# A change to a kernel

A Trainium2 kernel in raw Bass. Each change is traced through the code before it is run; then its result is given, and at the end why.

## The inputs

From the reference program:

~~~python
D_MODEL = 1024
BATCH = 1
SEQ = 256
DEPTH = 2
CHUNK = 64
EPS = 1e-6
F_MIN = 1e-6
DKA = 128
HA = D_MODEL // DKA
WA = HA * DKA
HB = 8
DKB = D_MODEL // HB
DVB = 2 * DKB
WB_QK = HB * DKB
WB_V = HB * DVB
ROPE_BASE = 10000.0
RET_GN_EPS = 1e-5
NC = 64
HC = D_MODEL // NC
WC = HC * NC
W_LORA = 64
A_LORA = 64
RWKV_GN_EPS = 64e-5
C_SHIFT = 3 * WC + 2 * W_LORA + 2 * A_LORA
IN_SIZES = (WA, WA, WA, WA, WA,
            WB_QK, WB_QK, WB_V, WB_V,
            C_SHIFT, WC,
            3 * D_MODEL)
IN_OFFSETS = tuple(int(v) for v in np.cumsum(IN_SIZES)[:-1])
N_IN = int(sum(IN_SIZES))
_first_inputs = first_inputs
_narrow_inputs = first_inputs
N_A_LAYERS = DEPTH // 2
N_B_LAYERS = DEPTH - N_A_LAYERS
D_FF = 2816
FFN_HALF = 0.5
MEM_TOKENS = 256
MEM_HEADS = 4
MEM_HEAD_DIM = 64
MEM_WIDTH = MEM_HEADS * MEM_HEAD_DIM
MIX_WIDTH = D_MODEL - MEM_WIDTH
CONV_CH = MIX_WIDTH
CONV_WIDTH = 3
MLA_HEADS = 6
QK_NOPE_DIM = 128
QK_ROPE_DIM = 64
V_HEAD_DIM = 128
Q_BLOCK = 128
def setup_inputs(seed=0):
    out = dict(first_inputs(seed))
    for name, value in second_inputs(seed + 1).items():
        if name != "x":
            out[name + "_2"] = value
    return out
def setup_inputs(seed=0):
    import zlib
    import numpy as np
    out = dict(_drawn_inputs(seed))
    spreads = {}
    factors = {'norm_g_2': 4.346,
     'mem_norm_g_2': 34.793,
     'g_mem_q_2': 42.979,
     'g_mem_k_2': 36.833,
     'g_q_lora_2': 36.054,
     'g_q_nope_2': 39.042,
     'g_q_rope_2': 63.225,
     'kv_norm_g_2': 36.483,
     'g_ckv_2': 45.263,
     'g_k_nope_2': 44.891,
     'g_k_rope_2': 57.421}
    for name, (base, spread) in spreads.items():
        noise = np.random.default_rng([zlib.crc32(name.encode()), seed]).standard_normal(out[name].shape)
        drawn = base * np.exp(spread * noise) if base else spread * noise
        out[name] = __import__('jax').numpy.asarray(drawn.astype(out[name].dtype))
    for name, factor in factors.items():
        out[name] = (out[name] * factor).astype(out[name].dtype)
    return out
~~~

## The kernel

This version passes the check below. Parts that the changes do not touch are left out, as marked.

~~~python
import math
from contextlib import ExitStack
import numpy as np
import concourse.bass as bass
from concourse import mybir
F32 = mybir.dt.float32
U32 = mybir.dt.uint32
I32 = mybir.dt.int32
ALU = mybir.AluOpType
ACT = mybir.ActivationFunctionType
AX = mybir.AxisListType
P = 128
D = 1024
T = 256
TT = T // P
KT = D // P
DEPTH = 2
HB = 8
DKA = 128
DVB = 256
# ... lines 21 to 24 left out
MIX = 768
MLA_H = 6
QR = 64
QLORA = 384
KVLORA = 256
MEM_H, MEM_D = 4, 64
EPS = 1e-6
# ... lines 32 to 57 left out
    cols, at = {}, 0
# ... lines 59 to 105 left out
    half = DKA // 2
# ... lines 107 to 126 left out
class Queue:
    def __init__(self, name, sem):
        self.name, self.sem, self.items = name, sem, []
        self.last = None
        self.before_next = []
        self.clock = 0.0
    def wait(self, *steps):
        self.before_next += [w for w in steps if w is not None]
    def do(self, fn, *after, chain=False):
# ... lines 136 to 138 left out
        if chain and self.last is not None:
            waits.append(self.last)
        step = Step(self)
        self.items.append((fn, waits, step))
        self.last = step
# ... lines 144 to 146 left out
    def dma(self, fn, sem_value, *after):
        def start(e):
            fn(e).then_inc(sem_value[0], 16)
        self.do(start, *after)
        return sem_value
    def count(self):
        for _, waits, _ in self.items:
# ... lines 154 to 158 left out
        for _, _, step in self.items:
# ... lines 160 to 177 left out
        self.base, self.size, self.at = base, size, base
class Stream:
    def __init__(self, part, tasks, before):
        self.part, self.tasks, self.before = part, list(tasks), before
# ... lines 182 to 186 left out
class Program:
    def __init__(self, nc, ctx, t):
        self.nc, self.ctx, self.t = nc, ctx, t
        def sb(name, n, dt=F32):
            return ctx.enter_context(nc.sbuf_tensor(name, [P, n], dt))
        def sem(name):
            return ctx.enter_context(nc.semaphore(name))
        self.sem = sem
        self.pe, self.dve, self.act, self.pool, self.sp = (
            Queue(n, sem(f"{n}_done")) for n in ("pe", "dve", "act", "pool", "sp"))
# ... lines 197 to 201 left out
        self.yT = sb("y_features", 2 * KT * T)
# ... lines 203 to 210 left out
        self.banks = [ctx.enter_context(nc.psum_tensor(f"bank{i}", [P, 512], F32)) for i in range(8)]
# ... lines 212 to 218 left out
    def ends(self):
        return [self.pe.last, self.dve.last, self.act.last, self.pool.last]
    def take(self, *shape):
        n = int(np.prod(shape))
        p = self.part
        assert p.at + n <= p.base + p.size, (p.at, n, p.base, p.size)
        a = self.arena_t[:, p.at:p.at + n]
        p.at += n
        return _view(a, shape)
    def bank(self):
        i = self.unused_banks.pop(0)
        return i, self.banks[i][:, :], self.bank_free[i]
    def release(self, i, *steps):
        self.bank_free[i] = list(steps)
        self.unused_banks.append(i)
    def const(self, name):
        o, n = CF[name]
        return self.cf[:, o:o + n]
# ... lines 237 to 239 left out
    def col(self, name, i=0):
        o = VC[name] + i
        return self.vec[:, o:o + 1]
    def load(self, dst, src, *after):
        s = self.sem(f"load{self.n_misc}")
        self.n_misc += 1
        return self.sp.dma(lambda e: e.dma_start(dst, src), (s, 16), *after)
    def weights(self, tensor, offset, kt, n):
        i = self.unused_slots.pop(0)
        self.slot_uses[i] += 1
        w = kt * n
        dst = self.ring[:, i * SLOT:i * SLOT + w]
        src = tensor[offset:offset + P * w].rearrange("(p f) -> p f", p=P)
        loaded = self.sp.dma(lambda e: e.dma_start(dst, src), (self.slot_sem[i], 16 * self.slot_uses[i]),
                             self.slot_reader[i])
        return i, dst.rearrange("p (k n) -> p k n", k=kt), loaded
# ... lines 256 to 258 left out
    def mm(self, out, lhsT, rhs, start, stop, *after):
        return self.pe.do(lambda e: e.matmul(out, lhsT, rhs, start=start, stop=stop, skip_group_check=True), *after)
    def transpose(self, out, in_, *after):
        eye = self.const("eye")
        return self.pe.do(lambda e: e.transpose(out, in_, eye), *after)
    def tt(self, q, out, a, b, op, *after):
        return q.do(lambda e: e.tensor_tensor(out, a, b, op), *after, chain=True)
    def ts(self, q, out, a, s1, op0, s2=None, op1=None, after=()):
        if op1 is None:
            return q.do(lambda e: e.tensor_scalar(out, a, s1, None, op0), *after, chain=True)
        return q.do(lambda e: e.tensor_scalar(out, a, s1, s2, op0, op1), *after, chain=True)
    def stt(self, out, a, s, b, op0, op1, *after):
        return self.dve.do(lambda e: e.scalar_tensor_tensor(out, a, s, b, op0, op1), *after, chain=True)
# ... lines 272 to 275 left out
    def activation(self, out, in_, func, *after, bias=None, scale=1.0, accum=None):
        kw = {}
        if bias is not None:
            kw["bias"] = bias
        if accum is not None:
            kw["accum_out"] = accum
        return self.act.do(lambda e: e.activation(out, in_, func, scale=scale, **kw), *after, chain=True)
# ... lines 283 to 285 left out
    def copy(self, q, out, in_, *after):
        if q is self.act:
            return q.do(lambda e: e.copy(out, in_), *after, chain=True)
        return q.do(lambda e: e.tensor_copy(out, in_), *after, chain=True)
    def memset(self, q, out, v, *after):
        return q.do(lambda e: e.memset(out, v), *after, chain=True)
    def rstd(self, out, in_, scale, eps, *after):
        s = self.ts(self.dve, out, in_, scale, ALU.mult, eps, ALU.add, after=after)
        r = self.activation(out, out, ACT.Sqrt, s)
        return self.dve.do(lambda e: e.reciprocal(out, out), r, chain=True)
def scratch_task(g, before):
    g.dve.wait(*before)
    g.act.wait(*before)
    g.pool.wait(*before)
def stage(g):
    g.part = Part(0, g.arena_size)
    g.scratch_free = g.ends()
    scratch_task(g, g.scratch_free)
def side_by_side(g, *streams):
    base, live = 0, []
    for size, tasks in streams:
        live.append(Stream(Part(base, size), tasks, g.ends()))
        base += size
    assert base <= g.arena_size, base
    while live:
        st = min(live, key=lambda st: max(g.pe.clock, st.ready_at))
        g.part = st.part
        if st.pieces is None:
            st.part.at = st.part.base
            st.pieces = st.tasks.pop(0)(st.before)
        try:
            st.ready_at = expected_start(next(st.pieces))
        except StopIteration as end:
            st.before, st.pieces, st.ready_at = end.value, None, 0.0
            if not st.tasks:
                live.remove(st)
def _view(a, shape):
    if len(shape) == 1:
        return a
# ... lines 325 to 356 stand in the diff
    for k0 in range(0, n_tiles, 2):
        b, bank, free = g.bank()
        ks = range(k0, min(k0 + 2, n_tiles))
        for j, k in enumerate(ks):
            for t in range(TT):
                tr = g.transpose(bank[:, j * T + t * P:j * T + (t + 1) * P], tile(k, t), free, ready)
        for j, k in enumerate(ks):
            done = g.ts(g.dve, out[:, k, :], bank[:, j * T:(j + 1) * T], g.col(gain, k), ALU.mult,
                        after=(tr, out_free))
        g.release(b, done)
    return done
def project_features(g, weight, x, x_ready, n_tiles, evacuate, kt=KT, c0=0, done=True):
    slot, w, loaded = weight
    for k0 in range(0, n_tiles, 2):
        b, bank, free = g.bank()
        m = min(2, n_tiles - k0)
        for j in range(m):
            for k in range(kt):
                c = c0 + (k0 + j) * P
                last = g.mm(bank[:, j * T:(j + 1) * T], w[:, k, c:c + P], x[:, k, :], k == 0, k == kt - 1,
                            free, loaded, x_ready)
                if k % 4 == 3 and (j, k) != (m - 1, kt - 1):
                    yield None
        if k0 + 2 >= n_tiles and done:
# ... lines 381 to 383 left out
def project_tokens(g, weight, x, x_ready, n, evacuate, kt=KT, c0=0, done=True):
    slot, w, loaded = weight
    for t in range(TT):
        b, bank, free = g.bank()
        for k in range(kt):
            last = g.mm(bank[:, 0:n], x[:, k, t * P:(t + 1) * P], w[:, k, c0:c0 + n], k == 0, k == kt - 1,
# ... lines 390 to 397 left out
    for _ in gen:
# ... lines 399 to 418 left out
class Layer:
    def __init__(self, g, l):
        self.g, self.l = g, l
        self.off, at = {}, 0
        for name, _, n in w_in_chunks():
            self.off[name] = (at, n)
            at += P * KT * n
    def w(self, name):
        at, n = self.off[name]
        return self.g.weights(self.g.t[f"w_in{self.l}"], at, KT, n)
def rwkv_codes(g, ly, h_ready):
    drain(shifted(g, ly, ly.w("codes"), 24, 2, g.codes, h_ready))
    return g.activation(g.codes[:, 0, :], g.codes[:, 0, :], ACT.Tanh, g.shift_done)
def shifted(g, ly, weight, tile0, n_tiles, out, h_ready, c0=0, done=True):
    l = ly.l
    def evacuate(b, bank, k0, last):
        m = bank.shape[1]
        for j in range(m):
            k = tile0 + k0 + j
            s = g.activation(out[:, k0 + j, :], bank[:, j, :], ACT.Copy, last, g.mu_ready,
                             scale=g.mu_rest[:, k:k + 1])
# ... lines 440 to 446 left out
    yield from project_features(g, weight, g.hT3, h_ready, n_tiles, evacuate, c0=c0, done=done)
def rwkv_quarter(g, ly, qt, h_ready, scratch_free):
    scratch_task(g, scratch_free)
    l, dve, pool, act = ly.l, g.dve, g.pool, g.act
    NT, NH = 2, 4
# ... lines 452 to 476 left out
    for t in range(TT):
        b, bank, free = g.bank()
        for n in range(NT):
            tr = g.transpose(bank[:, n * P:(n + 1) * P], v[:, n, t * P:(t + 1) * P], free, v_ready)
# ... lines 481 to 484 left out
    sq = g.tt(dve, ex, kk, kk, ALU.mult)
    yield sq
    for n0 in range(0, NT, 2):
        b, bank, free = g.bank()
        bank = bank.rearrange("p (j t) -> p j t", j=2)
# ... lines 490 to 494 left out
    for d in range(2):
        scores_read = pe_end
        for code, lora, loaded, bias, out in ((0, lora_w, lw, f"w0{d}{l}", sig), (1, lora_a, la, f"a0{d}{l}", a)):
# ... lines 498 to 549 left out
        for step, c in enumerate((0, 1) if d == 0 else (1, 0)):
# ... lines 551 to 553 left out
            xs = g.copy(dve, xT, g.const("eye").unsqueeze(1).to_broadcast([P, NH, P]))
            for h in range(NH):
                n, rows = h // 2, slice(64 * (h % 2), 64 * (h % 2) + 64)
                b, bank, free = g.bank()
                pair = kr[rows, n, c, :, :].rearrange("p s t -> p (s t)")
# ... lines 559 to 661 left out
    for n0 in range(0, NT, 2):
        b, bank, free = g.bank()
        bank = bank.rearrange("p (j t) -> p j t", j=2)
# ... lines 665 to 686 left out
    yT = g.y_of[branch]
    for n0 in range(0, n_tiles, 2):
        b, bank, free = g.bank()
# ... lines 690 to 703 left out
        g.y_ready[branch] = g.tt(dve, y, y, gate[:, n0:n0 + 2, :], ALU.mult)
        yield None
    return [tr, g.y_ready[branch]]
def hgrn_quarter(g, ly, qt, h_ready, scratch_free):
    scratch_task(g, scratch_free)
    l, dve, pool, act = ly.l, g.dve, g.pool, g.act
    NH = 2
# ... lines 711 to 714 left out
    at = g.take(TT, NH, P)
    cross = g.take(TT, NH, P)
    o = _view(bf.rearrange("p n t -> p (n t)"), (TT, NH * P))
    ss = g.take(TT * NH)
    totf, totb = g.take(NH * TT), g.take(NH * TT)
    done = {}
# ... lines 721 to 724 left out
    q_ready = done["q"]
    for d, (name, key, b_) in enumerate((("a_ff", kf, bf), ("a_fb", kb, bb))):
        def f_evacuate(b, bank, k0, last, d=d, key=key, b_=b_):
# ... lines 728 to 751 left out
        for src, dst, w in ((bf, k_, lf), (bb, tmp, lb)):
# ... lines 753 to 796 left out
    both = k_
    s = g.tt(dve, both, kf, kb, ALU.add)
    yield s
    b, bank, free = g.bank()
# ... lines 801 to 805 left out
    s_ = g.copy(act, at, bk, m)
    g.release(b, s_)
    diag = s_
    yield m
    for level in (P,) + LEVELS:
        ready = yield from scaled(level, m)
        yield ready
        b, bank, free = g.bank()
# ... lines 814 to 828 left out
        b, bank, free = g.bank()
# ... lines 830 to 836 left out
    sq = q_.rearrange("p n t -> p (n t)").rearrange("p (h v) -> p h v", v=P)
# ... lines 838 to 845 left out
def retention_quarter(g, ly, qt, h_ready, scratch_free):
    scratch_task(g, scratch_free)
    l, dve, pool, act = ly.l, g.dve, g.pool, g.act
    NH = 2
# ... lines 850 to 855 left out
    sq = _view(g.arena_t[:, g.part.base:g.part.base + 2 * NH * T], (TT * NH, DVB))
# ... lines 857 to 859 left out
        b, bank, free = g.bank()
        bank = bank.rearrange("p (j t) -> p j t", j=2)
# ... lines 862 to 868 left out
        def qk_evacuate(b, bank, k0, last, dst=dst):
# ... lines 870 to 872 left out
    for s_ in range(2):
        rotated = rotate((q, k)[s_], copied[s_])
        def v_evacuate(b, bank, t, last, s_=s_):
# ... lines 876 to 879 left out
    for s_ in range(2):
        def g_evacuate(b, bank, k0, last, s_=s_):
# ... lines 882 to 886 left out
        b, bank, free = g.bank()
        bank = bank.rearrange("p (j t) -> p j t", j=2)
# ... lines 889 to 893 left out
        b, bank, free = g.bank()
        bank = bank.rearrange("p (t v) -> p t v", t=TT)
# ... lines 896 to 903 left out
    dve.wait(os_)
# ... lines 905 to 908 left out
def branch_out(g, ly, branch, br, wname, kts, h_ready, scratch_free):
# ... lines 910 to 913 left out
    n_chunks = kts // KT
    m, s, gt = None, None, []
    for s_ in range(4):
        def m_evacuate(b, bank, k0, last, s=s):
            gt.append(g.activation(gates, bank, ACT.Sigmoid, last, s))
            g.release(b, gt[-1])
        yield from project_features(g, ly.w(f"m{br}{s_}"), g.hT3, h_ready, 2, m_evacuate)
        b, bank, free = g.bank()
        for c in range(n_chunks):
            slot, w, loaded = g.weights(g.t[wname], (s_ * n_chunks + c) * P * KT * 256, KT, 256)
            for j in range(2):
                for k in range(KT):
                    m = g.mm(bank[:, j * T:(j + 1) * T], w[:, k, j * P:(j + 1) * P],
                             g.y_of[branch][:, c * KT + k, :], k == 0 and c == 0 and j == 0,
                             k == KT - 1 and c == n_chunks - 1, free, loaded, g.y_ready[branch])
                    if k % 4 == 3 and (j, k) != (1, KT - 1):
# ... lines 930 to 934 left out
        mixed = g.mixT3[:, 2 * s_:2 * s_ + 2, :]
        if s_ not in g.mix_started:
            g.mix_started.add(s_)
# ... lines 938 to 940 left out
            g.tt(dve, mixed, mixed, part, ALU.add)
        g.release(b, s)
        yield None
    g.y_read[branch] = m
# ... lines 945 to 977 stand in the diff
        g.codes_ready = rwkv_codes(g, ly, h_ready)
        g.mix_started = set()
        rwkv = [lambda before, i=i: rwkv_quarter(g, ly, i, h_ready, before) for i in range(4)]
        rwkv.append(lambda before: branch_out(g, ly, "c", 2, f"w_c{l}", KT, h_ready, before))
        hgrn = [lambda before, i=i: hgrn_quarter(g, ly, i, h_ready, before) for i in range(4)]
        hgrn.append(lambda before: branch_out(g, ly, "a", 0, f"w_a{l}", KT, h_ready, before))
        ret = [lambda before, i=i: retention_quarter(g, ly, i, h_ready, before) for i in range(4)]
        ret.append(lambda before: branch_out(g, ly, "b", 1, f"w_b{l}", 2 * KT, h_ready, before))
        side_by_side(g, (RWKV_PART, rwkv), (HGRN_PART, hgrn), (RET_PART, ret))
        ready = into_residual(g, f"w_out{l}", g.mixT3, KT, 1.0, g.dve.last)
        g.mix_read = g.pe.last
    return ready
def final_norm(g, ready):
    stage(g)
# ... lines 992 to 1002 stand in the diff
        while out:
            yield out.pop(0)
    while out:
# ... lines 1006 to 1012 stand in the diff
    for c in range(FT):
        def evacuate(b, bank, k0, last, c=c):
            s = g.activation(silu[c % 2], bank[:, 0, :], ACT.Silu, last, used[c % 2])
            used[c % 2] = g.tt(g.dve, act_t[:, c, :], silu[c % 2], bank[:, 1, :], ALU.mult, s)
            g.release(b, used[c % 2])
        drain(project_features(g, g.weights(g.t[name + "w13"], c * P * KT * 256, KT, 256), g.hT3, h_ready, 2,
                               evacuate))
    return into_residual(g, name + "w2", act_t, FT, 0.5, g.dve.last)
def head_norm_features(g, src, n_tiles, ones, width, gain, out, sq, rs, ready, gain_step=0):
    dve = g.dve
    s = g.tt(dve, sq, src, src, ALU.mult, ready)
    for n0 in range(0, n_tiles, 2):
        b, bank, free = g.bank()
        m_ = min(2, n_tiles - n0)
        bk = bank.rearrange("p (j t) -> p j t", j=2)[:, 0:m_, :]
        for j in range(m_):
            m = g.mm(bk[:, j, :], g.const(ones), sq[:, n0 + j, :], True, True, free, s)
        g.release(b, g.rstd(rs[:, n0:n0 + m_, :], bk, 1.0 / width, EPS, m))
    return g.stt(out, src, g.col(gain), rs, ALU.mult, ALU.mult)
def softmax_rows(g, bank, n, p, stat, scale, m, bias=None):
    mx, sm = stat[:, 0:1], stat[:, 1:2]
    g.reduce(mx, bank, ALU.max, m)
    s = g.ts(g.dve, mx, mx, -scale, ALU.mult)
# ... lines 1036 to 1081 stand in the diff
    raw, sq, rs = g.take(2, T), g.take(2, T), g.take(2, T)
    for t in range(TT):
        s = g.activation(hn[:, t, :], mem[:, t, :], ACT.Square, ml, accum=ss[:, t:t + 1])
# ... lines 1085 to 1113 stand in the diff
                gc_ready = s
# ... lines 1115 to 1136 stand in the diff
    pi_ = g.take(TT)
    ang, n, r = g.take(TT, 32), g.take(TT, 32), g.take(TT, 32)
    pos = g.small[:, 128:130]
    pl = g.load(g.pos_i[:, :], g.t["positions"], g.scratch_free)
    g.copy(dve, pos, g.pos_i[:, :], pl)
    for t in range(TT):
        g.ts(dve, ang[:, t, :], g.const("inv_freq"), pos[:, t:t + 1], ALU.mult)
# ... lines 1144 to 1148 left out
    for out, turns, shift in ((g.sin_t, 0.0, 0.0), (g.cos_t, 0.25, math.pi / 2)):
        g.ts(dve, n, ang, 1.0 / (2 * math.pi), ALU.mult, turns, ALU.add)
        g.ts(dve, n, n, magic, ALU.add)
        g.ts(dve, n, n, magic, ALU.subtract)
        g.stt(r, n, -c1, ang, ALU.mult, ALU.add)
        g.stt(r, n, -c2, r, ALU.mult, ALU.add)
        g.stt(r, n, -c3, r, ALU.mult, ALU.add)
        if shift:
            g.ts(dve, r, r, shift, ALU.add)
        s = g.ts(dve, r, r, lim, ALU.min, -lim, ALU.max)
        a = g.activation(out, r, ACT.Sin, s)
        dve.wait(a)
    return a
def token_norm(g, src, groups, width, ss, sq, gain, out, ready):
    g.tt(g.dve, sq, src, src, ALU.mult, ready)
    g.reduce(ss, sq, ALU.add)
    g.rstd(ss, ss, 1.0 / width, EPS)
    shape = list(src.shape)
    s = g.tt(g.dve, out, src, ss.unsqueeze(2).to_broadcast(shape), ALU.mult)
    if gain is not None:
        s = g.tt(g.dve, out, out, gain.unsqueeze(1).to_broadcast(shape), ALU.mult)
    return s
def rope(g, z, heads, t, out, tmp, rope_ready):
    dve = g.dve
    cos = g.cos_t[:, t, :].unsqueeze(1).to_broadcast([P, heads, 32])
    sin = g.sin_t[:, t, :].unsqueeze(1).to_broadcast([P, heads, 32])
# ... lines 1175 to 1177 left out
    g.tt(dve, tmp, z2, sin, ALU.mult)
    g.tt(dve, o1, o1, tmp, ALU.subtract)
    g.tt(dve, o2, z2, cos, ALU.mult)
    g.tt(dve, tmp, z1, sin, ALU.mult)
    return g.tt(dve, o2, o2, tmp, ALU.add)
# ... lines 1183 to 1189 stand in the diff
    ss = g.take(8)
    kr, krr, tmp = g.take(TT, 64), g.take(TT, P), g.take(32)
    g_rope = g.take(64)
    ckvT = g.take(2, T)
    raw, sqk, rs = g.take(MLA_H, T), g.take(MLA_H, T), g.take(MLA_H, T)
    gl = g.load(g_rope, g.t["gk_rope"].partition_broadcast(P), g.scratch_free, g.dve.last, g.act.last)
    for c0, n_ in ((0, 256), (256, 64)):
        wt = g.weights(g.t["w_dkv"], c0 * P * KT, KT, n_)
        for b, bank, t, last in banks_of(project_tokens, g, wt, g.hT3, h_ready, n_):
            s = g.copy(g.act, c[:, t, c0:c0 + n_], bank, last)
            g.release(b, s)
    n = token_norm(g, c[:, :, 0:256], TT, 256, ss[:, 0:2], sq[:, :, 0:256], None, c[:, :, 0:256], s)
    token_norm(g, c[:, :, 256:320], TT, 64, ss[:, 2:4], sq[:, :, 256:320], g_rope, kr, gl)
# ... lines 1203 to 1206 left out
    b, bank, free = g.bank()
    for t in range(TT):
        tr = g.transpose(bank[:, t * P:(t + 1) * P], krr[:, t, :], free, r)
    krd = g.copy(g.act, krT, bank[:, 0:T], tr)
    g.release(b, krd)
    for b, bank, k0, last in banks_of(project_features, g, g.weights(g.t["w_ukv"], 0, 2, MIX), ckvT, ck, MLA_H, kt=2):
        s = g.copy(g.act, raw[:, k0:k0 + 2, :], bank, last)
        g.release(b, s)
    kn = head_norm_features(g, raw, MLA_H, "ones", 128, "kn_g", knT, sqk, rs, s)
    slot, w, loaded = g.weights(g.t["w_ukv"], P * 2 * MIX, 2, MIX)
    for c0, n_ in ((0, 512), (512, 256)):
        for b, bank, t, last in banks_of(project_tokens, g, (slot, w, loaded), ckvT, ck, n_, kt=2, c0=c0, done=n_ == 256):
# ... lines 1219 to 1268 stand in the diff
        for j in range(m_):
# ... lines 1270 to 1309 stand in the diff
    mem_v = g.mixT3[:, 2:4, :]
    krT = g.mixT3[:, 4, :]
    knT = g.yT3[:, KT:KT + 6, :]
    g.arena_size -= TT * MIX
    v = _view(g.arena_t[:, g.arena_size:g.arena_size + TT * MIX], (TT, MIX))
    for l in range(DEPTH):
# ... lines 1316 to 1328 stand in the diff
def build(nc, t, out, stop=None, dbg=None):
    with ExitStack() as ctx:
        g = Program(nc, ctx, t)
        g.codes_t = ctx.enter_context(nc.sbuf_tensor("codes", [P, 2 * T], F32))
        g.mu_t = ctx.enter_context(nc.sbuf_tensor("mu_rest", [P, 26], F32))
# ... lines 1334 to 1339 left out
        g.x3, g.hT3 = _view(g.x[:, :], (TT, D)), _view(g.hT[:, :], (KT, T))
        g.ya3 = _view(g.ya[:, :], (KT, T))
        g.yc3 = _view(g.yc[:, :], (KT, T))
        g.mixT3, g.yT3 = _view(g.mixT[:, :], (KT, T)), _view(g.yT[:, :], (2 * KT, T))
        g.x_loaded = g.load(g.x3, t["x"].rearrange("(t p) d -> p t d", p=P))
        g.vec_loaded = g.load(g.vec[:, :], t["vectors"])
        cf = g.load(g.cf[:, :], t["const_f"])
        cm = g.load(g.cm[:, :], t["const_m"])
        for q in (g.pe, g.dve, g.act, g.pool):
            q.wait(g.vec_loaded, cf, cm)
        g.scratch_free = []
        ready = block_one(g, 1 if stop == "layer0" else DEPTH)
        if stop is None:
            ready = final_norm(g, ready)
            ready = block_two(g, ready)
# ... lines 1355 to 1361 stand in the diff
            q.number()
        block = ctx.enter_context(nc.Block())
        @block.sync
        def _(e):
            g.sp.emit(e)
            e.wait_ge(stored, 16)
        @block.tensor
        def _(e):
            g.pe.emit(e)
        @block.vector
        def _(e):
            g.dve.emit(e)
        @block.scalar
        def _(e):
            g.act.emit(e)
        @block.gpsimd
        def _(e):
# ... lines 1379 to 1383 left out
def layout(inputs):
# ... lines 1385 to 1387 left out
    f["mem"] = a["mem_2"][0]
    f["positions"] = np.ascontiguousarray(a["positions_2"][0].reshape(TT, P).T)
    f["final_g"] = a["final_norm_g"]
    f["gk_rope"], f["gq_rope"] = a["g_k_rope_2"], a["g_q_rope_2"][0]
# ... lines 1392 to 1435 left out
    f["conv_in"] = np.concatenate([_tiles(w, 0, D, c, c + 256) for c in range(0, 2560, 256)])
    w = a["mla_w_in_2"][0]
    f["mla_in"] = np.concatenate([_tiles(w, 0, D, c, d) for c, d in ((0, 256), (256, QLORA), (QLORA, QLORA + 256))])
# ... lines 1439 to 1459 left out
~~~

## The check

Each version is built for the chip and then run in the instruction-level simulator with its race detector on. The run must end, and the outputs must be finite and agree with the reference within bounds. A version can fail by a data race, a semaphore race, a deadlock, NaN or inf, wrong values, a read of memory that it has not written, or a refusal by the build. The simulator fills memory that was never written with NaN and refuses most reads of bytes that still belong to an earlier tile.

## Change 1, to the kernel above

~~~diff
--- before.py
+++ after.py
@@ -325,32 +325,30 @@
     names = "abcdef"[:len(shape)]
     return a.rearrange(f"p ({' '.join(names)}) -> p {' '.join(names)}",
                        **{n: s for n, s in zip(names, shape)})
-def norm_features(g, src, gain, out, out_read, after=()):
+def norm_features(g, src, gain, out, out_read, ready):
     sq = g.take(TT, D)
     ss = g.take(TT)
     diag = g.take(TT, P)
+    one = g.take(1)
+    g.activation(one, g.const("ones")[:, 0:1], ACT.Sqrt)
+    banks = [g.bank() for _ in range(KT // 2)]
     for t in range(TT):
-        a = g.activation(sq[:, t, :], src[:, t, :], ACT.Square, *after, accum=ss[:, t:t + 1])
-    g.rstd(ss, ss, 1.0 / D, EPS, a)
-    for t in range(TT):
+        a = g.activation(sq[:, t, :], src[:, t, :], ACT.Square, ready[t], accum=ss[:, t:t + 1])
+        r = g.rstd(ss[:, t:t + 1], ss[:, t:t + 1], 1.0 / D, EPS, a)
         r = g.ts(g.dve, diag[:, t, :], g.const("eye"), ss[:, t:t + 1], ALU.mult)
-    done = [None, None]
-    for k0 in range(0, KT, 2):
-        b, bank, free = g.bank()
-        for j in range(2):
-            for t in range(TT):
-                m = g.mm(bank[:, j * T + t * P:j * T + (t + 1) * P], src[:, t, (k0 + j) * P:(k0 + j + 1) * P],
-                         diag[:, t, :], True, True, free, r)
-        i = (k0 // 2) % 2
-        for j in range(2):
-            if i == 0:
-                done[i] = g.ts(g.dve, out[:, k0 + j, :], bank[:, j * T:(j + 1) * T], g.col(gain, k0 + j), ALU.mult,
-                               after=(m, out_read))
-            else:
-                done[i] = g.activation(out[:, k0 + j, :], bank[:, j * T:(j + 1) * T], ACT.Copy, m, out_read,
-                                       scale=g.col(gain, k0 + j))
-        g.release(b, done[i])
-    return done
+        for k in range(KT):
+            b, bank, free = banks[k // 2]
+            o = (k % 2) * T + t * P
+            m = g.mm(bank[:, o:o + P], src[:, t, k * P:(k + 1) * P], diag[:, t, :], True, True, free, r)
+            if t == TT - 1:
+                src_ = bank[:, (k % 2) * T:(k % 2) * T + T]
+                if (k // 2) % 2 == 0:
+                    s = even = g.ts(g.dve, out[:, k, :], src_, g.col(gain, k), ALU.mult, after=(m, out_read))
+                else:
+                    s = odd = g.activation(out[:, k, :], src_, ACT.Copy, m, out_read, scale=g.col(gain, k))
+                if k % 2 == 1:
+                    g.release(b, s)
+    return [even, odd]
 def transpose_features(g, tile, n_tiles, gain, out, ready):
     done = None
     out_free = g.pe.last
@@ -945,33 +943,35 @@
     return [m, dve.last]
 def into_residual(g, wname, src, k_tiles, scale, ready):
     held = [g.bank() for _ in range(4)]
+    ends = [None] * 4
     for k0 in range(0, k_tiles, 2):
         slot, w, loaded = g.weights(g.t[wname], k0 * P * D, 2, D)
         for t in range(TT):
             for s_ in range(2):
                 b, bank, free = held[2 * t + s_]
                 for k in range(2):
-                    m = g.mm(bank, src[:, k0 + k, t * P:(t + 1) * P], w[:, k, s_ * 512:(s_ + 1) * 512],
-                             k0 + k == 0, k0 + k == k_tiles - 1, free, loaded, ready)
+                    ends[2 * t + s_] = g.mm(bank, src[:, k0 + k, t * P:(t + 1) * P], w[:, k, s_ * 512:(s_ + 1) * 512],
+                                            k0 + k == 0, k0 + k == k_tiles - 1, free, loaded, ready)
         g.slot_done(slot)
+    done = [None] * TT
     for i, (b, bank, _) in enumerate(held):
         xs = g.x3[:, i // 2, (i % 2) * 512:(i % 2) * 512 + 512]
         if scale == 1.0:
-            s = g.tt(g.dve, xs, bank, xs, ALU.add, m)
+            done[i // 2] = g.tt(g.dve, xs, bank, xs, ALU.add, ends[i])
         else:
-            s = g.stt(xs, bank, scale, xs, ALU.mult, ALU.add, m)
-        g.release(b, s)
-    return s
+            done[i // 2] = g.stt(xs, bank, scale, xs, ALU.mult, ALU.add, ends[i])
+        g.release(b, done[i // 2])
+    return done
 def block_one(g, n_layers=DEPTH):
     lower_bounds(g)
-    ready = g.x_loaded
+    ready = [g.x_loaded] * TT
     g.y_of = {"c": g.yc3, "a": g.ya3, "b": g.yT3}
     g.y_read, g.y_ready = {"a": None, "b": None, "c": None}, {}
     g.mix_read = None
     for l in range(n_layers):
         ly = Layer(g, l)
         stage(g)
-        h_ready = norm_features(g, g.x3, f"norm_g{l}", g.hT3, g.pe.last, after=(ready,))
+        h_ready = norm_features(g, g.x3, f"norm_g{l}", g.hT3, g.pe.last, ready)
         a, b_ = VC[f"mu0{l}"], VC[f"mu1{l}"]
         g.tt(g.dve, g.mu_rest, g.vec[:, a:a + 26], g.vec[:, b_:b_ + 26], ALU.add)
         g.mu_ready = g.ts(g.dve, g.mu_rest, g.mu_rest, -1.0, ALU.mult, 1.0, ALU.add)
@@ -992,11 +992,9 @@
     gain, sq, ss = g.take(D), g.take(TT, D), g.take(TT)
     gl = g.load(gain, g.t["final_g"].partition_broadcast(P), g.scratch_free)
     for t in range(TT):
-        s = g.activation(sq[:, t, :], g.x3[:, t, :], ACT.Square, ready, accum=ss[:, t:t + 1])
+        s = g.activation(sq[:, t, :], g.x3[:, t, :], ACT.Square, ready[t], accum=ss[:, t:t + 1])
     g.rstd(ss, ss, 1.0 / D, EPS, s)
-    for t in range(TT):
-        r = g.stt(g.x3[:, t, :], g.x3[:, t, :], ss[:, t:t + 1], gain, ALU.mult, ALU.mult, gl)
-    return r
+    return [g.stt(g.x3[:, t, :], g.x3[:, t, :], ss[:, t:t + 1], gain, ALU.mult, ALU.mult, gl) for t in range(TT)]
 def banks_of(stage, *args, **kw):
     out = []
     for _ in stage(*args, lambda *bank: out.append(bank), **kw):
@@ -1006,7 +1004,7 @@
         yield out.pop(0)
 def ffn(g, name, gain, ready):
     stage(g)
-    h_ready = norm_features(g, g.x3, gain, g.hT3, g.pe.last, after=(ready,))
+    h_ready = norm_features(g, g.x3, gain, g.hT3, g.pe.last, ready)
     act_t = g.take(FT, T)
     silu = [g.take(T) for _ in range(2)]
     used = [None, None]
@@ -1036,46 +1034,47 @@
     e = g.activation(p, bank, ACT.Exp, s, bias=mx, scale=scale, accum=sm)
     g.dve.do(lambda q: q.reciprocal(sm, sm), e, chain=True)
     return e, g.ts(g.dve, p, p, sm, ALU.mult)
-def memory_attention(g, l, q_raw, q_ready, out, mem_kT, mem_v, kv_ready):
-    sq, rs, q = g.take(2, T), g.take(2, T), g.take(2, T)
+def memory_queries(g, l, weight, q, h_ready):
+    raw, sq, rs = g.take(2, T), g.take(2, T), g.take(2, T)
+    for b, bank, k0, last in banks_of(project_features, g, weight, g.hT3, h_ready, 2):
+        s = g.copy(g.act, raw, bank, last)
+        g.release(b, s)
+        yield s
+    return head_norm_features(g, raw, 2, "block_ones", MEM_D, f"mq_g{l}", q, sq, rs, s)
+def memory_heads(g, pair, q, q_ready, out, mem_kT, mem_v, kv_ready, out_free):
     ps = [g.take(T) for _ in range(2)]
     stat = [g.take(2) for _ in range(2)]
     pT = [g.take(2, T) for _ in range(2)]
-    qn = head_norm_features(g, q_raw, 2, "block_ones", MEM_D, f"mq_g{l}", q, sq, rs, q_ready)
-    out_free = g.pe.last
-    turn, pe_used, tr_used = 0, [None, None], [None, None]
-    ob, obank, ofree = None, None, None
-    for h in range(MEM_H):
-        rows = slice(64 * (h % 2), 64 * (h % 2) + 64)
+    tr_used = [None, None]
+    ob, obank, ofree = g.bank()
+    for h in (0, 1):
+        rows = slice(64 * h, 64 * h + 64)
         for t in range(TT):
-            i = turn % 2
-            turn += 1
             b, bank, free = g.bank()
-            m = g.mm(bank[:, 0:T], q[rows, h // 2, t * P:(t + 1) * P], mem_kT[rows, h // 2, :], True, True,
-                     free, qn, kv_ready)
-            g.act.wait(tr_used[i])
-            e, pr = softmax_rows(g, bank[:, 0:T], T, ps[i], stat[i], MEM_D ** -0.5, m)
+            m = g.mm(bank[:, 0:T], q[rows, pair, t * P:(t + 1) * P], mem_kT[rows, pair, :], True, True,
+                     free, q_ready, kv_ready)
+            g.act.wait(tr_used[t])
+            e, pr = softmax_rows(g, bank[:, 0:T], T, ps[t], stat[t], MEM_D ** -0.5, m)
             g.release(b, e)
+            yield pr
             b, bank, free = g.bank()
             for j in range(2):
-                tr = g.transpose(bank[:, j * P:(j + 1) * P], ps[i][:, j * P:(j + 1) * P], free, pr)
-            tr_used[i] = tr
-            c = g.copy(g.act, pT[h % 2][:, :, t * P:(t + 1) * P],
-                       bank[:, 0:2 * P].rearrange("p (j q) -> p j q", j=2), tr, pe_used[h % 2])
+                tr = g.transpose(bank[:, j * P:(j + 1) * P], ps[t][:, j * P:(j + 1) * P], free, pr)
+            tr_used[t] = tr
+            c = g.copy(g.act, pT[h][:, :, t * P:(t + 1) * P],
+                       bank[:, 0:2 * P].rearrange("p (j q) -> p j q", j=2), tr)
             g.release(b, c)
-        if h % 2 == 0:
-            ob, obank, ofree = g.bank()
+            yield c if t == TT - 1 else None
         for j in range(2):
-            m = g.mm(obank[rows, 0:T], mem_v[:, j, h * 64:(h + 1) * 64], pT[h % 2][:, j, :], j == 0, j == 1, ofree, c)
-        pe_used[h % 2] = m
-        if h % 2 == 1:
-            done = g.copy(g.act, out[:, h // 2, :], obank[:, 0:T], m, out_free)
-            g.release(ob, done)
-    return done
-def memory_kv(g, l, kT, v):
-    stage(g)
+            m = g.mm(obank[rows, 0:T], mem_v[:, j, (2 * pair + h) * 64:(2 * pair + h + 1) * 64], pT[h][:, j, :],
+                     j == 0, j == 1, ofree, c)
+    done = g.copy(g.act, out, obank[:, 0:T], m, out_free)
+    g.release(ob, done)
+    g.y_parts.append(done)
+    return [m, done]
+def memory_kv(g, l, kT, v, scratch_free):
     mem = g.take(TT, D)
-    ml = g.load(mem, g.t["mem"].rearrange("(t p) d -> p t d", p=P), g.scratch_free)
+    ml = g.load(mem, g.t["mem"].rearrange("(t p) d -> p t d", p=P), scratch_free)
     ss = g.take(TT)
     hn = g.take(TT, D)
     mT = g.take(KT, T)
@@ -1085,29 +1084,42 @@
     g.rstd(ss, ss, 1.0 / D, EPS, s)
     for t in range(TT):
         n = g.ts(g.dve, hn[:, t, :], mem[:, t, :], ss[:, t:t + 1], ALU.mult)
+    yield n
     m_ready = transpose_features(g, lambda k, t: hn[:, t, k * P:(k + 1) * P], KT, f"mem_g{l}", mT, n)
+    yield m_ready
     for b, bank, k0, last in banks_of(project_features, g, g.weights(g.t["w_mem"], l * P * KT * 512, KT, 256),
                                       mT, m_ready, 2):
         s = g.copy(g.act, raw, bank, last)
         g.release(b, s)
+        yield None
     kr = head_norm_features(g, raw, 2, "block_ones", MEM_D, f"mk_g{l}", kT, sq, rs, s)
     for b, bank, t, last in banks_of(project_tokens, g, g.weights(g.t["w_mem"], (2 * l + 1) * P * KT * 256, KT, 256),
                                      mT, m_ready, 256):
         s = g.copy(g.act, v[:, t, :], bank, last)
         g.release(b, s)
+        yield None
     return [kr, s]
-def conv_mixer(g, h_ready, yT, mem_kT, mem_v, kv_ready):
+def memory_task(g, pair, q, yT, kT, v, y_free, scratch_free):
+    scratch_task(g, scratch_free)
+    return (yield from memory_heads(g, pair, q, g.qm_ready, yT[:, 6 + pair, :], kT, v, g.kv_ready, y_free))
+def memory_stream(g, l, weight, kT, v, q, scratch_free):
+    scratch_task(g, scratch_free)
+    g.kv_ready = yield from memory_kv(g, l, kT, v, scratch_free)
+    g.qm_ready = yield from memory_queries(g, l, weight(), q, g.h_ready)
+    return [g.pe.last, g.dve.last, g.act.last]
+def conv_mixer(g, ready, gain, yT, scratch_free):
+    scratch_task(g, scratch_free)
     dve = g.dve
     CT = MIX // P
     u = g.take(CT, T + 2)
     gb = g.take(CT, T)
     gc = g.take(CT, T)
-    qm = g.take(2, T)
+    g.h_ready = norm_features(g, g.x3, gain, g.hT3, g.pe.last, ready)
+    yield g.h_ready[0]
     z = g.memset(g.pool, u[:, :, 0:2], 0.0)
-    tiles, at = [], 0
-    for c in range(10):
+    for c in range(9):
         wt = g.weights(g.t["conv_in"], c * P * KT * 256, KT, 256)
-        for b, bank, k0, last in banks_of(project_features, g, wt, g.hT3, h_ready, 2):
+        for b, bank, k0, last in banks_of(project_features, g, wt, g.hT3, g.h_ready, 2):
             n = c * 2
             if n < CT:
                 s = g.copy(g.act, gc[:, n:n + 2, :], bank, last)
@@ -1115,22 +1127,20 @@
             elif n < 2 * CT:
                 s = g.tt(dve, u[:, n - CT:n - CT + 2, 2:T + 2], bank, gc[:, n - CT:n - CT + 2, :], ALU.mult,
                          last, gc_ready)
-            elif n < 3 * CT:
+            else:
                 s = g.copy(g.act, gb[:, n - 2 * CT:n - 2 * CT + 2, :], bank, last)
                 gb_ready = s
-            else:
-                s = g.copy(g.act, qm, bank, last)
-                qm_ready = s
             g.release(b, s)
-    y_free = g.pe.last
+            yield None
     for n in range(CT):
         y = gc[:, n, :]
         g.ts(dve, y, u[:, n, 0:T], g.col("conv0", n), ALU.mult, after=(z,))
         g.stt(y, u[:, n, 1:T + 1], g.col("conv1", n), y, ALU.mult, ALU.add)
         g.stt(y, u[:, n, 2:T + 2], g.col("conv2", n), y, ALU.mult, ALU.add)
-        s = g.tt(dve, yT[:, n, :], y, gb[:, n, :], ALU.mult, gb_ready, y_free)
-    d = memory_attention(g, 0, qm, qm_ready, yT[:, CT:CT + 2, :], mem_kT, mem_v, kv_ready)
-    return [s, d]
+        s = g.tt(dve, yT[:, n, :], y, gb[:, n, :], ALU.mult, gb_ready, g.y_free)
+        yield None
+    g.y_parts.append(s)
+    return [last, s]
 def rope_tables(g):
     stage(g)
     dve = g.dve
@@ -1183,7 +1193,7 @@
 def shared_kv(g, ready, knT, krT, v):
     rope_ready = rope_tables(g)
     stage(g)
-    h_ready = norm_features(g, g.x3, "kv_g", g.hT3, g.pe.last, after=(ready,))
+    h_ready = norm_features(g, g.x3, "kv_g", g.hT3, g.pe.last, ready)
     dve = g.dve
     c = g.take(TT, 320)
     sq = g.take(TT, 320)
@@ -1219,50 +1229,50 @@
             s = g.copy(g.act, v[:, t, c0:c0 + n_], bank, last)
             g.release(b, s)
     return [krd, kn, s, rope_ready]
-def mla_mixer(g, h_ready, yT, knT, krT, v, shared_ready, mem_kT, mem_v, kv_ready):
+def mla_queries(g, ready, gain, keep, scratch_free):
+    scratch_task(g, scratch_free)
     dve = g.dve
+    qn, qrT = keep
+    g.h_ready = h_ready = norm_features(g, g.x3, gain, g.hT3, g.pe.last, ready)
+    yield h_ready[0]
     cq, sq = g.take(TT, QLORA), g.take(TT, QLORA)
     ss = g.take(TT * MLA_H)
-    qm = g.take(2, T)
     cqT = g.take(3, T)
-    qn, sqn, rs = g.take(MLA_H, T), g.take(MLA_H, T), g.take(MLA_H, T)
+    raw, sqn, rs = g.take(MLA_H, T), g.take(MLA_H, T), g.take(MLA_H, T)
     qr = g.take(TT, MLA_H * QR)
     qrr = g.take(TT, MLA_H * QR)
     tmp = g.take(MLA_H, 32)
     g_rope = g.take(QR)
-    qrT = g.take(3, T)
-    ps = [g.take(T) for _ in range(2)]
-    stat = [g.take(2) for _ in range(2)]
-    pT = [g.take(2, T) for _ in range(2)]
-    gl = g.load(g_rope, g.t["gq_rope"].partition_broadcast(P), g.scratch_free, g.dve.last, g.act.last)
+    gl = g.load(g_rope, g.t["gq_rope"].partition_broadcast(P), scratch_free)
     for c0, n_ in ((0, 256), (256, 128)):
         wt = g.weights(g.t["mla_in"], c0 * P * KT, KT, n_)
         for b, bank, t, last in banks_of(project_tokens, g, wt, g.hT3, h_ready, n_):
             s = g.copy(g.act, cq[:, t, c0:c0 + n_], bank, last)
             g.release(b, s)
-    for b, bank, k0, last in banks_of(project_features, g, g.weights(g.t["mla_in"], P * KT * QLORA, KT, 256), g.hT3,
-                                              h_ready, 2):
-        qm_ready = g.copy(g.act, qm, bank, last)
-        g.release(b, qm_ready)
+            yield None
     n = token_norm(g, cq, TT, QLORA, ss[:, 0:TT], sq, None, cq, s)
+    yield n
     cr = transpose_features(g, lambda k, t: cq[:, t, k * P:(k + 1) * P], 3, "qlora_g", cqT, n)
+    yield cr
     for n0, nt in ((0, 4), (4, 2)):
         wt = g.weights(g.t["w_uq"], n0 * P * QLORA, 3, nt * P)
         for b, bank, k0, last in banks_of(project_features, g, wt, cqT, cr, nt, kt=3):
-            s = g.copy(g.act, sqn[:, n0 + k0:n0 + k0 + 2, :], bank, last)
+            s = g.copy(g.act, raw[:, n0 + k0:n0 + k0 + 2, :], bank, last)
             g.release(b, s)
-    qraw = sqn
-    sq2 = g.take(MLA_H, T)
-    q_ready = head_norm_features(g, qraw, MLA_H, "ones", 128, "qn_g", qn, sq2, rs, s)
+            yield None
     wt = g.weights(g.t["w_uq"], MIX * QLORA, 3, MLA_H * QR)
     for b, bank, t, last in banks_of(project_tokens, g, wt, cqT, cr, MLA_H * QR, kt=3):
-        s = g.copy(g.act, qr[:, t, :], bank, last)
-        g.release(b, s)
+        s2 = g.copy(g.act, qr[:, t, :], bank, last)
+        g.release(b, s2)
+        yield None
+    g.q_ready = head_norm_features(g, raw, MLA_H, "ones", 128, "qn_g", qn, sqn, rs, s)
+    s = s2
     heads = qr.rearrange("p t (h d) -> p (t h) d", d=QR)
     token_norm(g, heads, TT * MLA_H, QR, ss, sq.rearrange("p t (h d) -> p (t h) d", d=QR), g_rope, heads, [s, gl])
     for t in range(TT):
         r = rope(g, qr[:, t, :].rearrange("p (h d) -> p h d", d=QR), MLA_H, t,
                  qrr[:, t, :].rearrange("p (h d) -> p h d", d=QR), tmp, None)
+    yield r
     for k0 in range(0, 3, 2):
         b, bank, free = g.bank()
         m_ = min(2, 3 - k0)
@@ -1270,40 +1280,47 @@
             for t in range(TT):
                 tr = g.transpose(bank[:, j * T + t * P:j * T + (t + 1) * P],
                                  qrr[:, t, (k0 + j) * P:(k0 + j + 1) * P], free, r)
-        qr_ready = g.copy(g.act, qrT[:, k0:k0 + m_, :], bank.rearrange("p (j t) -> p j t", j=2)[:, 0:m_, :], tr)
-        g.release(b, qr_ready)
+        g.qr_ready = g.copy(g.act, qrT[:, k0:k0 + m_, :], bank.rearrange("p (j t) -> p j t", j=2)[:, 0:m_, :], tr)
+        g.release(b, g.qr_ready)
+    return [tr, g.q_ready, g.qr_ready]
+def mla_heads(g, heads, keep, yT, knT, krT, v, shared_ready, y_free, scratch_free):
+    scratch_task(g, scratch_free)
+    dve = g.dve
+    qn, qrT = keep
     scale = (P + QR) ** -0.5
-    y_free = g.pe.last
-    turn, tr_used, pe_used = 0, [None, None], [None, None]
-    for h in range(MLA_H):
+    ps = [g.take(T) for _ in range(2)]
+    stat = [g.take(2) for _ in range(2)]
+    pT = g.take(2, T)
+    tr_used, pe_used = [None, None], None
+    for h in heads:
         rows = slice(64 * (h % 2), 64 * (h % 2) + 64)
         for t in range(TT):
-            i = turn % 2
-            turn += 1
             n_keys = (t + 1) * P
             qs = slice(t * P, (t + 1) * P)
             b, bank, free = g.bank()
-            g.mm(bank[:, 0:n_keys], qn[:, h, qs], knT[:, h, 0:n_keys], True, False, free, q_ready, shared_ready)
-            m = g.mm(bank[:, 0:n_keys], qrT[rows, h // 2, qs], krT[rows, 0:n_keys], False, True, qr_ready)
+            g.mm(bank[:, 0:n_keys], qn[:, h, qs], knT[:, h, 0:n_keys], True, False, free, g.q_ready, shared_ready)
+            m = g.mm(bank[:, 0:n_keys], qrT[rows, h // 2, qs], krT[rows, 0:n_keys], False, True, g.qr_ready)
             g.tt(dve, bank[:, t * P:n_keys], bank[:, t * P:n_keys], g.const("causal"), ALU.add, m)
-            g.act.wait(tr_used[i])
-            e, pr = softmax_rows(g, bank[:, 0:n_keys], n_keys, ps[i][:, 0:n_keys], stat[i], scale, None)
+            g.act.wait(tr_used[t])
+            e, pr = softmax_rows(g, bank[:, 0:n_keys], n_keys, ps[t][:, 0:n_keys], stat[t], scale, None)
             g.release(b, e)
+            yield pr
             b, bank, free = g.bank()
             for j in range(t + 1):
-                tr = g.transpose(bank[:, j * P:(j + 1) * P], ps[i][:, j * P:(j + 1) * P], free, pr)
-            tr_used[i] = tr
-            c = g.copy(g.act, pT[h % 2][:, 0:t + 1, qs],
-                       bank[:, 0:n_keys].rearrange("p (j q) -> p j q", j=t + 1), tr, pe_used[h % 2])
+                tr = g.transpose(bank[:, j * P:(j + 1) * P], ps[t][:, j * P:(j + 1) * P], free, pr)
+            tr_used[t] = tr
+            c = g.copy(g.act, pT[:, 0:t + 1, qs],
+                       bank[:, 0:n_keys].rearrange("p (j q) -> p j q", j=t + 1), tr, pe_used)
             g.release(b, c)
-        b, bank, free = g.bank()
-        g.mm(bank[:, 0:T], v[:, 0, h * P:(h + 1) * P], pT[h % 2][:, 0, :], True, False, free, c)
-        m = g.mm(bank[:, P:T], v[:, 1, h * P:(h + 1) * P], pT[h % 2][:, 1, P:T], False, True)
-        pe_used[h % 2] = m
+            yield c if t == TT - 1 else None
+        b, bank, free = g.bank()
+        g.mm(bank[:, 0:T], v[:, 0, h * P:(h + 1) * P], pT[:, 0, :], True, False, free, c)
+        pe_used = m = g.mm(bank[:, P:T], v[:, 1, h * P:(h + 1) * P], pT[:, 1, P:T], False, True)
         s = g.copy(g.act, yT[:, h, :], bank[:, 0:T], m, y_free)
         g.release(b, s)
-    d = memory_attention(g, 1, qm, qm_ready, yT[:, 6:8, :], mem_kT, mem_v, kv_ready)
-    return [s, d]
+        yield None
+    g.y_parts.append(s)
+    return [m, pr, s]
 def block_two(g, ready):
     yT = g.yT3[:, 0:KT, :]
     mem_kT = g.mixT3[:, 0:2, :]
@@ -1316,13 +1333,26 @@
         if l == 1:
             shared = shared_kv(g, ready, knT, krT, v)
         ready = ffn(g, f"f{l}0", f"n2_0{l}", ready)
-        kv_ready = memory_kv(g, l, mem_kT, mem_v)
-        stage(g)
-        h_ready = norm_features(g, g.x3, f"n2_1{l}", g.hT3, g.pe.last, after=(ready,))
+        g.y_free, g.y_parts = g.pe.last, []
+        gain, y_free = f"n2_1{l}", g.y_free
+        attention = [lambda before, i=i: memory_task(g, i, mem_q, yT, mem_kT, mem_v, y_free, before) for i in range(2)]
         if l == 0:
-            y_ready = conv_mixer(g, h_ready, yT, mem_kT, mem_v, kv_ready)
+            mem_q = g.yc3[:, 0:2, :]
+            side_by_side(
+                g, (9000, [lambda before: conv_mixer(g, ready, gain, yT, before)]),
+                (10300, [lambda before: memory_stream(g, 0, lambda: g.weights(g.t["conv_in"], 9 * P * KT * 256, KT, 256),
+                                                      mem_kT, mem_v, mem_q, before)] + attention))
         else:
-            y_ready = mla_mixer(g, h_ready, yT, knT, krT, v, shared, mem_kT, mem_v, kv_ready)
+            mem_q, keep = g.yc3[:, 0:2, :], (g.ya3[:, 0:MLA_H, :], g.yc3[:, 2:5, :])
+            side_by_side(
+                g, (11100, [lambda before: mla_queries(g, ready, gain, keep, before)]),
+                (9300, [lambda before: memory_stream(g, 1, lambda: g.weights(g.t["mla_in"], P * KT * QLORA, KT, 256),
+                                                     mem_kT, mem_v, mem_q, before)]))
+            side_by_side(
+                g, *[(1100, [lambda before, i=i: mla_heads(g, (i, i + 3), keep, yT, knT, krT, v, shared, y_free,
+                                                           before)]) for i in range(3)],
+                *[(1600, [task]) for task in attention])
+        y_ready = g.y_parts
         ready = into_residual(g, f"w_out2{l}", yT, KT, 1.0, y_ready)
         ready = ffn(g, f"f{l}1", f"n2_2{l}", ready)
     return ready
@@ -1355,7 +1385,7 @@
         elif stop == "block1":
             ready = final_norm(g, ready)
         stored = g.sem("stored")
-        g.sp.dma(lambda e: e.dma_start(out.rearrange("(t p) d -> p t d", p=P), g.x3), (stored, 16), ready)
+        g.sp.dma(lambda e: e.dma_start(out.rearrange("(t p) d -> p t d", p=P), g.x3), (stored, 16), *ready)
         for q in g.queues:
             q.count()
         for q in g.queues:
~~~

### Trace

1. Hunks in order.
- `norm_features`: takes four banks at once, loops t outside and k inside, evacuates inside the t = 1 pass; adds `one` with a Sqrt; `ready` becomes a list.
- `into_residual`: each add waits on `ends[i]` instead of the last matmul `m`; returns one step per t.
- `block_one`, `final_norm`, `ffn`, `shared_kv`, the final store: pass `ready` as a list.
- `memory_attention` splits into `memory_queries` and `memory_heads`; `obank` held over a head pair; `pe_used` dropped.
- `memory_kv`, `conv_mixer`, `mla_queries`, `mla_heads` become generators; `qn`, `qrT`, `mem_q` move into `ya3` and `yc3`.
- `block_two`: `side_by_side` with parts 9000+10300, 11100+9300, 3×1100+2×1600.

2. New `norm_features`, banks. T = 256, P = 128, KT = 8, TT = 2. `banks[k // 2]` gives four banks; `o = (k % 2) * T + t * P`.
- t = 0: k = 0 writes bank A columns 0:128, k = 1 writes A 256:384, and so on to k = 7, bank D 256:384.
- t = 1, k = 0: matmul writes A 128:256. Then `src_ = bank[:, 0:256]`, and `g.ts(g.dve, out[:, k, :], src_, ..., after=(m, out_read))` reads A 0:256 on VectorE once that matmul completes.
- t = 1, k = 1: `g.mm(bank[:, o:o + P], ..., True, True, free, r)` writes A 384:512. Its waits are `free`, the bank's previous readers, and `r`, the `diag` step of t = 1.

3. Is the k = 1 matmul ordered against the VectorE read of step 2? `r` stands before that read on the DVE queue, so waiting on it says nothing about the read. `mm` calls `self.pe.do(...)` without `chain`, and no printed line adds the evacuation step to the TensorE waits. In the other direction the read waits on the k = 0 matmul only: `m` is bound at that moment to k = 0. So the TensorE write of A 384:512 and the VectorE read of A 0:256 both become ready when the k = 0 matmul is done, with no semaphore between them. Both cover all 128 partitions, so every quadrant is shared. The Trainium skill, page "PSUM — Partial Sum Buffer", states that two engines on one bank and quadrant collide even at disjoint columns, and that the guard must go by bank rather than by address. This is an unordered TensorE write and VectorE read of one bank.

4. What did the removed block carry? There all four matmuls of a bank were issued first, and both evacuations waited on `m`, the last of them. The same PSUM page states that matmuls complete in program order, so that one wait covered the bank. The new loop loses that for every even k.
- k = 2, 3: bank B, ScalarE `g.activation(out[:, k, :], src_, ACT.Copy, m, ...)` reads 0:256 while k = 3 writes 384:512.
- k = 4, 5 on bank C (VectorE) and k = 6, 7 on bank D (ScalarE) repeat it.
The odd k reads wait on the bank's last matmul and are sound; `g.release(b, s)` hands on the later read, chained behind the earlier on the same engine. The first call is in `block_one`, l = 0, right after `lower_bounds` and `stage`.

5. The rest of that function. Do the `True, True` matmuls spoil t = 0 data? Each start clears written-bits only; nothing accumulates, and the columns 0:128, 128:256, 256:384, 384:512 are each written before they are read. `one` reads the constant `ones` after `q.wait(g.vec_loaded, cf, cm)` and the `stage` waits; nothing reads it. `diag[:, t, :]` follows the reciprocal through `chain=True`. `src[:, t]` reaches TensorE through `r`, `a`, `ready[t]`.

6. `into_residual`. Bank i is last written by `ends[i]` (k0 = last, k = 1), and the add on bank i waits on exactly that; later matmuls go to the other three banks. `done[t]` is the second add of tile t, chained behind the first. The matmuls read `src` and `w`, never `x3`, so the early adds conflict with nothing. The store takes `*ready`, both steps.

7. Space in floats against `p.size`.
- `conv_mixer`: u 6×258 = 1548, gb 1536, gc 1536, norm 2048+2+256+1 = 2307; 6927 ≤ 9000.
- `memory_stream`: mem 2048, ss 2, hn 2048, mT 2048, raw/sq/rs 1536, queries 1536; 9218 ≤ 9300, 36872 of 37200 bytes.
- `mla_queries`: 2307, cq+sq 1536, ss 12, cqT 768, three of 1536 = 4608, qr+qrr 1536, tmp 192, g_rope 64; 11023 ≤ 11100, 44092 of 44400 bytes.
- `mla_heads`: 512+4+512 = 1028 ≤ 1100. `memory_heads`: 512+4+1024 = 1540 ≤ 1600.
The value of `g.arena_size` is left out, so `assert base <= g.arena_size` for 20400 cannot be checked.

8. Bank supply. Every `g.bank()` in the new generators is released before the next `yield`, except `ob`. `norm_features` needs four with none held elsewhere, since the mixer stream is listed first. In the five-stream stage two `ob` banks are held plus one in passing: three of eight.

9. New names. `g.h_ready` is set in the first piece of the first stream, before `memory_queries` can read it; all clocks tie at the start and `min` picks that stream, assuming the left-out initial `ready_at` is equal. `g.q_ready`, `g.qr_ready`, `g.kv_ready`, `g.qm_ready` are set before the tasks that read them. `mem_q` = `yc3[:, 0:2]`, `qrT` = `yc3[:, 2:5]`, `qn` = `ya3[:, 0:6]` are disjoint; the allocation of `ya` and `yc` is left out. The layer-1 write of `mem_q` follows `scratch_task` on `g.ends()`, which includes the last TensorE step.

10. `memory_heads`. `pT[h]` is written once per task, so the dropped `pe_used` guarded no reuse. `obank` rows 0:64 get h = 0 and rows 64:128 get h = 1, different quadrants, each group opening with `j == 0`; the copy waits on the last `m`. `ps[t]` reuse is guarded by `g.act.wait(tr_used[t])`; if another stream's ScalarE step consumes that wait, the chain carries it on. A second task in the same part starts behind `[m, done]`.

11. `mla_heads`. The single `pT` is rewritten for head i+3 after `pe_used`, the last matmul that read it. `pT[:, 1, 0:P]` is never written, and the read takes `pT[:, 1, P:T]` only. `y_parts` holds each stream's last ScalarE copy, and `into_residual` waits on all of them. Whether `expected_start` accepts `None` rests on left-out lines.

12. Weighing. The fault of steps 3 and 4 is missing order on every schedule, four banks per call, and it is met in the first norm of layer 0, ahead of all block-two code. Only a build refusal could precede it, and the sums of step 7 fit their parts, with the arena total unseen. The bytes read are not the bytes written, so values may come out right; the finding is a bank conflict. The forecast is a PSUM bank race between TensorE and the evacuating engine in `norm_features`.

Verdict before the run: it fails with a data race (chance of passing: 12 in 100).

### Result

The version failed with a data race.

~~~text
PsumBankConflict: PSUM bank conflict (core 0): DVE READ(bank0) and the earlier PE WRITE(bank0) both use PSUM bank 0, partitions 0-31, and nothing orders them: the earlier instruction is PE instruction #10 and engine DVE is only synchronized with PE instructions through #9.
Prior Instruction I-781 :  PE Matmult out=[dt.float32@bank0_set+384:[[512, 128], [1, 128]]] in=[dt.float32@arena_set+2178:[[23430, 128], [1, 128]], dt.float32@x_tokens_set+1152:[[2048, 128], [1, 128]]] start_tensor_calc=True stop_tensor_calc=True tile_size=(128, 128) tile_position=(0, 0)  update:S[pe_done]++1
Current Instruction I-11803 : DVE TensorScalarPtr wait:S[dve_done]>=17 out=[dt.float32@h_features_set:[[2048, 128], [1, 256]]] in=[dt.float32@bank0_set:[[512, 128], [1, 256]], dt.float32@vectors_set+32:[[477, 128], [1, 1]]] op0=AluOpType.mult reverse0=False op1=AluOpType.bypass reverse1=False apply_transpose=False is_tensor_scalar_addr=False is_scalar_tensor_tensor=False is_tensor_tensor_scan=False negate_second_output=False  update:S[dve_done]++1
~~~

## Trying a fix

Steps 3 and 4 found this fault. PE #10 (I-781) is the `k = 1` matmul of `t = 1`, writing bank0 from column 384; DVE I-11803 reads bank0 columns 0:256 knowing PE only through #9. Both evacuations must wait for the bank's last matmul, on all four banks.

~~~diff
--- before.py
+++ after.py
@@ -341,12 +341,12 @@
             o = (k % 2) * T + t * P
             m = g.mm(bank[:, o:o + P], src[:, t, k * P:(k + 1) * P], diag[:, t, :], True, True, free, r)
-            if t == TT - 1:
-                src_ = bank[:, (k % 2) * T:(k % 2) * T + T]
-                if (k // 2) % 2 == 0:
-                    s = even = g.ts(g.dve, out[:, k, :], src_, g.col(gain, k), ALU.mult, after=(m, out_read))
-                else:
-                    s = odd = g.activation(out[:, k, :], src_, ACT.Copy, m, out_read, scale=g.col(gain, k))
-                if k % 2 == 1:
-                    g.release(b, s)
+            if t == TT - 1 and k % 2 == 1:
+                for j in (k - 1, k):
+                    src_ = bank[:, (j % 2) * T:(j % 2) * T + T]
+                    if (k // 2) % 2 == 0:
+                        s = even = g.ts(g.dve, out[:, j, :], src_, g.col(gain, j), ALU.mult, after=(m, out_read))
+                    else:
+                        s = odd = g.activation(out[:, j, :], src_, ACT.Copy, m, out_read, scale=g.col(gain, j))
+                g.release(b, s)
     return [even, odd]
 def transpose_features(g, tile, n_tiles, gain, out, ready):
~~~

Both reads of a bank now wait on its odd-k matmul of `t = 1`, the last write there; later matmuls use other banks. No tile or bank is added. The message's arena row of 23430 floats, less 1536 for `v`, likely leaves 21894 for the 20400 of `mla_queries` and `memory_stream`. The remaining risk is a second fault in the block-two streams, which rest partly on left-out lines; their printed waits look complete. Chance of passing: 82 in 100.

The patched version passed the check.

The run confirms the cause and, for the simulator, the rest of change 1 as patched; no run tested the other hunks alone, and the patched version was not run on a chip. The patch cures the fault. It gives up the overlap of an even k's evacuation with the odd k's matmul in that bank. The forecast's `arena` total, marked likely, rested on left-out lines.

## Why change 1 failed

The Trainium skill, page "PSUM — Partial Sum Buffer", decides the case: two engines on one bank and quadrant need order even at disjoint columns. Before the change, both evacuations waited on the last of the bank's matmuls, which complete in program order. A chip would be harmed where the accesses overlap in time (not run): by that page, overlap raises `PSUM_COLLISION`, and colliding readers mostly get wrong data.

The trace in hindsight. Step 3 decided it, on the pair set out in step 2; steps 2 to 4 hold for bank 0. The ScalarE conflicts of step 4 were not reported, since the run stopped at bank 0; the patched version orders them too. Step 12's "values may come out right" leaves out the wrong reads that the PSUM page reports on collision. Step 10 leaves out that in the old code heads 2 and 3 rewrote `pT`: `pe_used` named that reuse, but the copy's wait on `tr`, a later TensorE step, already covered it. The new code needs no such wait within a task, since each task writes each `pT[h]` once. Steps 7, 9 and 11 named left-out lines: `g.arena_size`, the initial `ready_at`, `expected_start`. Step 8 rested, unmarked, on the left-out ends of `project_features` and `project_tokens`. The patched version keeps those parts unchanged and passes, which settles these doubts for the build and the simulator.

To carry over. When a raw Bass change moves a PSUM evacuation into the matmul loop, list for each read the matmuls that still write the same bank and quadrant, at any column. Each of them must be ordered against the read: for example, the read waits on it or on a later matmul, or it waits on the read.
